# A change to a kernel

A Trainium2 kernel in raw Bass. Each change is traced through the code before it is run; then its result is given, and at the end why.

## The inputs

From the reference program:

~~~python
D_MODEL = 1024
BATCH = 1
SEQ = 256
DEPTH = 2
HEAD_DIM = 64
N_Q_HEADS = 8
N_KV_HEADS = 2
GQA_GROUP = N_Q_HEADS // N_KV_HEADS
ATTN_WIDTH = N_Q_HEADS * HEAD_DIM
KV_WIDTH = N_KV_HEADS * HEAD_DIM
QKV_COLS = ATTN_WIDTH + 2 * KV_WIDTH
CONV_WIDTH = D_MODEL - ATTN_WIDTH
IN_COLS = QKV_COLS + 3 * CONV_WIDTH
D_FF = 2752
BLOCK = 128
WINDOW = 128
N_BUCKETS = 32
MAX_DISTANCE = 128
GRID_W = 64
ROPE_THETA = 10000.0
SHORT_K = 3
HYENA_EMB = 33
HYENA_FILTER_WIDTH = 64
HYENA_MIN_DECAY = math.log(1e-2) / 0.3
HYENA_MAX_DECAY = math.log(1e-2) / 1.5
EPS = 1e-6
NEG_INF = -1e30
N_EVEN = (DEPTH + 1) // 2
N_ODD = DEPTH // 2
DEPTH_2 = 1
MEM_LEN = 256
LRU_WIDTH = 512
LRU_BLOCKS = 8
LRU_BLOCK = LRU_WIDTH // LRU_BLOCKS
CONV_WIDTH_2 = 4
LRU_C = 8.0
MLA_HEADS = 8
QK_NOPE = 64
QK_ROPE = 32
QK_HEAD = QK_NOPE + QK_ROPE
V_DIM = 64
Q_LORA = 256
KV_LORA = 128
MLA_WIDTH = MLA_HEADS * V_DIM
Q_BLOCK = 128
MIX_WIDTH = LRU_WIDTH + MLA_WIDTH
OFF_Y = LRU_WIDTH
MEM_HEADS = 4
def setup_inputs(seed=0):
    out = dict(first_inputs(seed))
    for name, value in second_inputs(seed + 1).items():
        if name != "x":
            out[name + "_2"] = value
    return out
def setup_inputs(seed=0):
    import zlib
    import numpy as np
    out = dict(_drawn_inputs(seed))
    spreads = {}
    factors = {'rel_table': 3.23,
     'norm_g': 3.282,
     'a_qk_g': 8.0,
     'a_sink': 8.0,
     'b_conv_b': 7.248,
     'c_qk_g': 8.0,
     'd_conv_b': 4.168,
     'd_f_b1': 4.389,
     'd_f_b2': 4.673,
     'd_f_b3': 3.906,
     'd_f_freq': 7.364,
     'lru_b_a_2': 64.0,
     'lru_b_i_2': 64.0,
     'q_a_norm_2': 2.679,
     'mla_q_norm_2': 3.827,
     'mla_k_norm_2': 2.885,
     'mem_attn_norm_2': 8.0,
     'mem_norm_2': 8.0,
     'mem_q_norm_2': 8.0,
     'mem_k_norm_2': 8.0,
     'ffn_conv_b_2': 64.0,
     'lru_conv_b_2': 3.65,
     'lru_out_norm_2': 4.334,
     'mla_out_norm_2': 4.944,
     'ffn_norm_2': 8.0}
    for name, (base, spread) in spreads.items():
        noise = np.random.default_rng([zlib.crc32(name.encode()), seed]).standard_normal(out[name].shape)
        drawn = base * np.exp(spread * noise) if base else spread * noise
        out[name] = __import__('jax').numpy.asarray(drawn.astype(out[name].dtype))
    for name, factor in factors.items():
        out[name] = (out[name] * factor).astype(out[name].dtype)
    return out
~~~

## The kernel

This version passes the check below. Parts that the changes do not touch are left out, as marked.

~~~python
import math
import numpy as np
import concourse.bass as bass
from concourse import mybir
ACT = mybir.ActivationFunctionType
ALU = mybir.AluOpType
AXX = mybir.AxisListType.X
F32 = mybir.dt.float32
F32R = mybir.dt.float32r
I32 = mybir.dt.int32
P = 128
S = 256
D = 1024
KD = D // P
HD = 64
# ... lines 16 to 23 stand in the diff
PADL, PADR = 3, 3
PW = S + PADL + PADR
NPROJ = 19
# ... lines 27 to 32 left out
def columns(spec):
    at, out = 0, {}
    for name, n in spec:
        out[name] = (at, n)
# ... lines 37 to 43 stand in the diff
    ("lru_norm", 4), ("mla_norm", 4), ("mem_attn_norm", 8), ("mem_norm", 8), ("memq_norm", 1),
    ("memk_norm", 1), ("ffn_norm", 8), ("fconv_w", 3 * 2 * NFF), ("fconv_b", 2 * NFF),
    ("eps", 1), ("inv", 1), ("halfpi", 1)])
CONST, N_CONST = columns([
    ("ones", P), ("ident", P), ("ind2", 8 * 16), ("ind1", 8 * 16), ("indt", 8 * P), ("swap", P), ("swap96", P), ("krsel", P),
    ("cf", 2 * S), ("sf", 2 * S), ("ci", 2 * S), ("si", 2 * S), ("cos", S), ("sin", S)])
# ... lines 50 to 65 stand in the diff
    def ffn(f):
        for c in range(NFF + 1):
            names = [("w1", f, c), ("w3", f, c)] if c < NFF else []
            names += [("w2", f, c - 1)] if c > 0 else []
            items.append((("ffn", f, c), UNIT * len(names)))
            units.extend((n, ("ffn", f, c), UNIT * k) for k, n in enumerate(names))
            if c in MODS_OF.get(f, {}):
                items.append((("mod", MODS_OF[f][c]), ITEM))
# ... lines 74 to 91 left out
ITEMS, UNITS = stream_plan()
# ... lines 93 to 106 left out
class Signals:
    def __init__(self, nc, known):
        self.nc, self.known, self.now, self.sems, self.found = nc, known, {}, {}, {}
# ... lines 110 to 113 left out
    def mark(self, family, *key, n=1):
        self.now[family] = self.now.get(family, 0) + n
        assert (family, key) not in self.found, (family, key)
        self.found[family, key] = self.now[family]
        return self.sem(family), n
    def at(self, family, *key):
# ... lines 120 to 126 stand in the diff
        return nc.alloc_sbuf_tensor(name, [P, cols], dt)
    ring = sb("ring", RING * ITEM)
    WH = sb("WH", PARTS * UNIT, F32R)
    WL = sb("WL", PARTS * UNIT, F32R)
    par, con = sb("par", N_PARAM), sb("con", N_CONST)
    def chunks(name, n, dt=F32):
        return sb(name, n * S, dt)[:, :].rearrange("p (c t) -> p c t", t=S)
# ... lines 134 to 146 stand in the diff
    hstd, hrstd = sb("hstd", S), sb("hrstd", S)
    att = sb("att", ITEM)
    pr = att[:, 0:1024].rearrange("p (a q k) -> p a q k", a=2, q=2)
    pt = att[:, 1024:2048].rearrange("p (a k q) -> p a k q", a=2, k=2)
    V = att[:, 2048:3072].rearrange("p (t n) -> p t n", t=2)
    small = sb("small", 25)
    rates = sb("rates", 48)
# ... lines 154 to 169 stand in the diff
        return par[0:rows, a:a + n]
    def cst(name, i=0, n=None, rows=P):
        a, w = CONST[name]
# ... lines 173 to 179 stand in the diff
    ones = cst("ones")
    ident = cst("ident")
    def slot(name):
        i = PLACE[name] % RING
        return ring[:, i * ITEM:i * ITEM + COLS[name]]
    def landed(name):
        if name[0] == "mod":
            k = MOD_SLOT[name[1]]
# ... lines 188 to 199 stand in the diff
        last = {}
        for u, (_, item, _) in enumerate(UNITS):
            if item == name:
                last[low_engine(u)] = (f"low_{low_engine(u)}", u)
        return list(last.values())
    def unit_used(u):
        name = UNITS[u][0]
        if name[0] in ("w1", "w3", "w2"):
            if name[0] == "w2" and name[2] == NFF - 1:
# ... lines 209 to 215 left out
    def raw(u):
        _, item, col = UNITS[u]
# ... lines 218 to 268 left out
    def head_sq(k, j):
        N = HEADS[k]
# ... lines 271 to 329 left out
    def att_read(a, c):
        return ("mixed" if a == "m" else "low_att"), a, c
    ROPE_ORDER = {"c": (4, 0, 5, 1, 2, 3), "mq": range(8), "mk": range(8)}
    CONV_BANK = (3, 2, 0, 3)
    with nc.Block() as block:
# ... lines 335 to 376 stand in the diff
                    sp.dma_start(memt, mem_d).then_inc(*mark("mem_in", n=16))
            for m in range(KD):
                sp.wait_ge(*at("x_added", "ffn4", m))
                sp.dma_start(out_d[:, m, :], X[:, m, :]).then_inc(*mark("out_stored", m, n=16))
            sp.wait_ge(*at("out_stored", KD - 1))
        @block.tensor
        def _(pe):
            reader = {}
            def take(b, *who):
# ... lines 386 to 408 stand in the diff
            def norm_pair(k, l):
                take(6, "stat_root", l)
# ... lines 411 to 421 left out
            def norm_follows(k):
                def between(j):
                    if j == 2:
                        take(6, "stat_root", k)
                    norm_sum_chunk(k, j - 2)
                return between
            def norm_end(k, first):
# ... lines 429 to 435 stand in the diff
                    b = bank[4 + c % 2]
                    take(4 + c % 2, *(("g32", f, c) if f < 4 else ("up_padded", c)))
                    if c == 0:
                        return first_up(b)
                    for a, u in enumerate(up_units(f, c)):
                        o = b[:, a * S:(a + 1) * S]
                        pe.wait_ge(*at("high", u))
                        for k in range(KD):
# ... lines 444 to 467 left out
                def down(c):
# ... lines 469 to 494 left out
                    for m in range(KD):
# ... lines 496 to 498 left out
                for c in range(NFF + 1):
                    if c < NFF:
# ... lines 501 to 508 stand in the diff
                        pe.matmul(bank[6][0:8, :], bst("rel_table", 32), bst("onehot", 32), start=True, stop=True)\
                            .then_inc(*mark("line_sum"))
                    if f == 2:
                        filter_step(c)
            def filter_step(c):
                if c in (2, 4, 6):
                    i = c // 2 - 1
                    take(6, "net_arg", i)
# ... lines 517 to 572 left out
            def head_sum(k):
                N = HEADS[k]
# ... lines 575 to 581 left out
            def head_spread(k):
                N = HEADS[k]
# ... lines 584 to 599 left out
            def attention(a, waits, between=lambda h: None):
                A = ATT[a]
# ... lines 602 to 611 left out
                def attend(h):
# ... lines 613 to 616 left out
                    pe.wait_ge(*at("turned", a, h))
# ... lines 618 to 623 left out
                for h in range(n):
# ... lines 625 to 633 left out
                        scores(h + 2)
                    if h > 0:
# ... lines 636 to 652 stand in the diff
                        head_spread(a)
                proj(f"win{l}", *norm_parts(("sub", l, 1)), between=between)
                if l == 0:
                    attention("a", lambda h: [("head_normed", "a", 5)])
                else:
                    for t in range(2):
                        take(4 + t, "z_copied", t)
# ... lines 660 to 704 left out
            pe.wait_ge(*landed(("mla", 0)))
# ... lines 706 to 711 left out
            pe.wait_ge(*landed(("lru", 0)))
# ... lines 713 to 764 left out
        def _(act):
            rstd_read, hstd_read = [], []
            sq_read, cursor = [], [0, 0]
            def split_to(last):
                while cursor[0] <= min(last, len(UNITS) - 1):
                    u = cursor[0]
                    act.wait_ge(*landed(UNITS[u][1]))
# ... lines 772 to 775 left out
            def load_table(func):
                act.activation(small[:, 24:25], prm("eps"), func).then_inc(*mark("table", cursor[1]))
# ... lines 778 to 783 left out
            def begin_squares(k):
                N = NORMS[k]
# ... lines 786 to 792 left out
            def root(k):
                N = NORMS[k]
# ... lines 795 to 802 left out
            def highs(k):
                N = NORMS[k]
                for c in range(N["n"]):
                    act.wait_ge(*at("scaled", k, c))
                    o = XH[:, N["at"] + c, :]
                    if N["shift"] is None:
                        ins = act.activation(o, norm_sq(k, c), ACT.Copy)
                    else:
                        ins = act.activation(o, norm_sq(k, c), ACT.Identity, bias=N["shift"][:, c:c + 1])
                    ins.then_inc(*mark("norm_high", k, c))
            def norm(k, waits):
                load_table(ACT.Sqrt)
                squares(k, waits)
                root(k)
                highs(k)
# ... lines 818 to 828 left out
            def ffn(f):
# ... lines 830 to 861 left out
            def filter_step(c):
# ... lines 863 to 866 left out
                if c in (12, 13):
# ... lines 868 to 871 left out
                    ins = act.activation(sq_f[:, a], h_dec[:, a], ACT.Square)
                    if a == 1:
                        ins.then_inc(*mark("filter_squared"))
                        sq_read.append(("knorm_sum",))
                if c == 16:
                    act.wait_ge(*at("knorm_sum"))
                    act.activation(knorm[:, 4:8], bank[6][:, 0:4], ACT.Sqrt, bias=prm("eps")).then_inc(*mark("knorm_root"))
                if 17 <= c < 21:
                    a, f = (c - 17) // 2, (c - 17) % 2
                    act.wait_ge(*at("spectrum_sum", a, f))
                    act.activation(KF[:, a, f, :], bank[6 + f], ACT.Copy).then_inc(*mark("spectrum", a, f))
# ... lines 883 to 912 left out
            def head_squares(k, waits):
                N = HEADS[k]
# ... lines 915 to 932 left out
            def attention(a, between=lambda h: None):
                A = ATT[a]
                n = len(A["heads"])
                def exps(h):
# ... lines 937 to 939 left out
                    if A["sink"]:
                        act.activation(small[:, 8 + 2 * (h % 2):10 + 2 * (h % 2)], small[:, 2 * (h % 2):2 * (h % 2) + 2],
                                       ACT.Exp, bias=prm("sink", h)).then_inc(*mark("sink_exped", a, h))
                    for t in range(2):
                        src = sc[:, h % 2, t, :] if A["sink"] else bank[4 + h % 2][:, t * S:(t + 1) * S]
                        last = act.activation(pr[:, h % 2, t, :], src, ACT.Exp, bias=small[:, 2 * (h % 2) + t:2 * (h % 2) + t + 1],
                                              scale=1.0 if A["sink"] else A["scale"],
                                              accum_out=small[:, 4 + 2 * (h % 2) + t:5 + 2 * (h % 2) + t])
# ... lines 948 to 956 left out
                for h in range(n):
# ... lines 958 to 962 left out
                    act.activation(pt[:, h % 2, :, :], bank[6 + h % 2].rearrange("p (u q) -> p u q", u=2), ACT.Copy)\
                        .then_inc(*mark("turned", a, h))
                    if h > 0:
                        leave(h - 1)
# ... lines 967 to 973 stand in the diff
                norm(("sub", l, 1), added(f"ffn{2 * l}"))
                name, a = f"win{l}", "ac"[l]
# ... lines 976 to 997 left out
            def gates(d):
                for g in range(2):
                    for c in range(4):
                        act.wait_ge(*at("lru_product", d, g, c))
                        act.activation(LRU[d]["R" if g == 0 else "I"][:, c, :], bank[c][:, 0:S], ACT.Sigmoid,
                                       bias=prm("l_ba" if g == 0 else "l_bi", 4 * d + c)).then_inc(*mark("lru_gate", d, g, c))
# ... lines 1004 to 1081 left out
        def _(pool):
            steps = [0]
            def step(ins):
                steps[0] += 1
                ins.then_inc(*mark("pool_step", steps[0]))
                pool.wait_ge(*at("pool_step", steps[0]))
            def pool_conv(o, t, src, first, taps, w, b, done):
                tap = lambda k: src[:, first + k:first + k + S]
                ins = pool.tensor_scalar(o, tap(0), w(0), b, ALU.mult, ALU.add)
                for k in range(1, taps):
                    step(ins)
                    step(pool.tensor_scalar(t, tap(k), w(k), None, ALU.mult))
                    ins = pool.tensor_tensor(o, o, t, ALU.add)
                ins.then_inc(*mark(*done))
                pool.wait_ge(*at(*done))
            for u, (name, _, _) in enumerate(UNITS):
# ... lines 1098 to 1127 left out
                        step(pool.tensor_tensor(h, h, LRU[1]["I"][:, c, :], ALU.add))
                        pool.tensor_tensor(gel[:, c, :], gel[:, c, :], h, ALU.mult).then_inc(*mark("lru_out", c))
                if name == ("w2", 2, 12):
                    pool.wait_ge(*at("filter_squared"))
                    pool.tensor_tensor(sq_f[:, 0], sq_f[:, 0], sq_f[:, 1], ALU.add).then_inc(*mark("filter_both"))
                    pool.wait_ge(*at("filter_both"))
                    pool.tensor_tensor(sq_f[:, 0, 0], sq_f[:, 0, 0], sq_f[:, 0, 1], ALU.add).then_inc(*mark("filter_power"))
        @block.vector
        def _(dve):
            steps, cursor = [0], [0]
            def link(ins):
                steps[0] += 1
                ins.then_inc(*mark("dve_step", steps[0]))
                dve.wait_ge(*at("dve_step", steps[0]))
# ... lines 1142 to 1155 left out
            def norm(k, between=None):
                norm_root(k)
                norm_parts_of(k, between)
            def norm_root(k):
                dve.wait_ge(*at("stat_root", k))
                link(dve.reciprocal(norm_rstd(k), norm_rstd(k)))
            def norm_parts_of(k, between=None):
                N = NORMS[k]
# ... lines 1164 to 1171 left out
            def norm_scale(k, chunks):
                N = NORMS[k]
# ... lines 1174 to 1177 left out
            def norm_lows(k):
                N = NORMS[k]
                for c in range(N["n"]):
                    dve.wait_ge(*at("norm_high", k, c))
                    sq, xl, xh = norm_sq(k, c), XL[:, N["at"] + c, :], XH[:, N["at"] + c, :].bitcast(F32)
                    if N["shift"] is None:
                        ins = dve.tensor_tensor(xl, sq, xh, ALU.subtract)
# ... lines 1185 to 1214 stand in the diff
                else:
                    ins = dve.scalar_tensor_tensor(X[:, m, :], src, gate[:, m:m + 1], X[:, m, :], ALU.mult, ALU.add)
                ins.then_inc(*mark("x_added", stage, m))
            def conv(o, src, first, taps, w, b, last=None):
                tap = lambda k: src[:, first + k:first + k + S]
                link(dve.tensor_scalar(o, tap(0), w(0), b, ALU.mult, ALU.add))
                for k in range(1, taps):
                    ins = dve.scalar_tensor_tensor(o, tap(k), w(k), o, ALU.mult, ALU.add)
                    if k < taps - 1 or last is None:
                        link(ins)
# ... lines 1225 to 1231 stand in the diff
                    dve.memset(small[:, 0:1], 0.0).then_inc(*mark("gu_pads"))
                for c in range(NFF):
                    if f == 4:
# ... lines 1235 to 1237 left out
                        for a in range(2):
                            col = a * NFF + c
# ... lines 1240 to 1251 left out
                    if c >= 2:
                        dve.wait_ge(*at("ffn_down", f, c - 2))
                    link(dve.tensor_copy(GH[:, c % 2, :], G32))
# ... lines 1255 to 1272 stand in the diff
                gate = None
                if f < 4:
                    dve.wait_ge(*at("ada_gate", f // 2, 2 * (f % 2)))
                    gate = adav[:, 3 * (f // 2) + 2 * (f % 2), 1, :]
                for m in range(KD):
                    dve.wait_ge(*at("ffn_out", f, m | 1))
                    add_x(f"ffn{f}", m, bank[m // 2][:, (m % 2) * S:(m % 2 + 1) * S], gate)
            def start_step(c):
                if c == 9:
                    dve.wait_ge(*at("line_sum"))
                    dve.wait_ge(*at("bias_in"))
                    dve.tensor_tensor(line, bank[6][0:8, :], bst("mask", 8), ALU.add).then_inc(*mark("line_ready"))
# ... lines 1285 to 1310 left out
            def filter_step(c):
# ... lines 1312 to 1319 left out
                if 8 <= c < 12:
                    a, t = (c - 8) // 2, c % 2
                    dve.wait_ge(*at("filter", a, t))
                    ins = dve.tensor_tensor(h_dec[:, a, t, :], bank[6 + t], fst("decay", 512 * t, 512), ALU.mult)
                    if a == 1 and t == 0:
                        link(ins)
                        ins = dve.memset(h_dec[0:1, 1, 0, :], 0.0)
                    ins.then_inc(*mark("decayed", a, t))
# ... lines 1328 to 1354 left out
            def split_conv(l, c):
                dve.tensor_copy(XH[:, 4 + c, :], MIX[:, 4 + c, :]).then_inc(*mark("high_conv", l, c))
                dve.wait_ge(*at("high_conv", l, c))
                dve.tensor_tensor(XL[:, 4 + c, :], MIX[:, 4 + c, :], XH[:, 4 + c, :].bitcast(F32), ALU.subtract)\
                    .then_inc(*mark("low_conv", l, c))
# ... lines 1360 to 1363 left out
            def head_scale(k):
                N = HEADS[k]
# ... lines 1366 to 1369 left out
            def rope(k):
                cos, sin, _, r = ROPES[k]
                order = ROPE_ORDER[k]
                for i, j in enumerate(order):
# ... lines 1374 to 1384 left out
                    dve.tensor_tensor(s, s, t, ALU.add).then_inc(*mark("rotated", k, j))
            def attention(a, between=lambda h: None):
                A = ATT[a]
# ... lines 1388 to 1391 left out
                def maxima(h):
                    dve.wait_ge(*at("scores", a, h))
                    if h >= 2:
                        dve.wait_ge(*at("exped", a, h - 2))
                    mx = small[:, 12 + 2 * (h % 2):14 + 2 * (h % 2)]
                    if A["sink"]:
                        for t in range(2):
                            ins = dve.scalar_tensor_tensor(sc[:, h % 2, t, :], bank[4 + h % 2][:, t * S:(t + 1) * S], A["scale"],
                                                           rel[:, h, P * (1 - t):P * (1 - t) + S], ALU.mult, ALU.add)
                        ins.then_inc(*mark("scored", a, h))
                        dve.wait_ge(*at("scored", a, h))
                        link(dve.tensor_reduce(mx, sc[:, h % 2], AXX, ALU.max))
                        ins = dve.tensor_scalar(neg(h), mx, prm("sink", h), -1.0, ALU.max, ALU.mult)
                    else:
                        link(dve.tensor_reduce(mx, bank[4 + h % 2].rearrange("p (q k) -> p q k", q=2), AXX, ALU.max))
                        ins = dve.tensor_scalar(neg(h), mx, -A["scale"], None, ALU.mult)
                    ins.then_inc(*mark("negmax", a, h))
                def low(c):
# ... lines 1410 to 1412 left out
                    dve.tensor_tensor(XL[:, c, :], bank[c % 4][:, 0:S], XH[:, c, :].bitcast(F32), ALU.subtract)\
                        .then_inc(*mark("low_att", a, c))
# ... lines 1415 to 1430 left out
                if per == 1:
                    low(n - 2)
# ... lines 1433 to 1447 stand in the diff
                else:
                    norm(("sub", 1, 0))
                ffn(2 * l)
                norm(("sub", l, 1))
                name = f"win{l}"
                if l == 0:
                    dve.wait_ge(*at("line_out"))
                    def gated_conv(j):
# ... lines 1456 to 1458 left out
                        link(dve.tensor_tensor(PR[:, 11 + c, body], PR[:, 11 + c, body], PR[:, j, body], ALU.mult))
                        o = MIX[:, 4 + c, :]
# ... lines 1461 to 1470 stand in the diff
                            head_scale("a")
                        if j >= 17:
# ... lines 1473 to 1482 left out
                else:
# ... lines 1484 to 1503 left out
                    def convolved(h):
                        if h < 2:
# ... lines 1506 to 1515 left out
                            dve.tensor_tensor(Y[:, 1, h, :], Y[:, 1, h, :], YT, ALU.add).then_inc(*mark("spectra_mult", h))
                        elif 3 <= h < 7:
# ... lines 1518 to 1521 left out
                            dve.scalar_tensor_tensor(X1[:, c, :], bank[CONV_BANK[c]][:, 0:S], knorm[:, c:c + 1],
                                                     X1[:, c, :], ALU.mult, ALU.add).then_inc(*mark("convolved", c))
# ... lines 1524 to 1548 left out
                link(dve.tensor_tensor(L["I"], L["I"], L["X"], ALU.mult))
# ... lines 1550 to 1559 left out
            for d in range(2):
# ... lines 1561 to 1563 left out
                dve.scalar_tensor_tensor(L["R"], L["X"], 1.0, L["R"], ALU.add, ALU.mult).then_inc(*mark("lru_var", d))
            head_scale("mk")
            rope("mk")
            def states(h):
                if 1 <= h < 5:
# ... lines 1569 to 1571 left out
                    for c in (2 * ((h - 1) % 2), 2 * ((h - 1) % 2) + 1):
# ... lines 1573 to 1575 left out
                        dve.tensor_tensor_scan(h_, a_, b_, 0.0, ALU.mult, ALU.add).then_inc(*mark("lru_state", d, c))
# ... lines 1577 to 1612 left out
def put(out, table, name, value, i=0):
    value = np.asarray(value)
    a = table[name][0] + i
    out[:value.shape[0], a:a + value.shape[1]] = value
def constants():
    con = np.zeros((P, N_CONST), np.float32)
    bi, fi = np.zeros((32, N_BIAS), np.float32), np.zeros((P, N_FILTER), np.float32)
# ... lines 1620 to 1648 left out
    rows = (np.arange(P) % 64) // 2
    put(con, CONST, "cos", np.cos(ang.astype(np.float64)).T[rows])
    put(con, CONST, "sin", np.sin(ang.astype(np.float64)).T[rows])
# ... lines 1652 to 1655 left out
    put(fi, FILTER, "z", z.T)
    deltas = np.abs(np.linspace(math.log(1e-2) / 0.3, math.log(1e-2) / 1.5, 512, dtype=np.float32))
    put(fi, FILTER, "decay", tiled(np.exp(-tt * deltas)))
    r = np.arange(511) - 255
    onehot = np.zeros((32, 512))
    onehot[t5_bucket(r), np.arange(511)] = 1
    put(bi, BIAS, "onehot", onehot)
    mask = np.full((8, 512), NEG_INF)
    mask[:, :511][:, np.abs(r) <= 128] = 0
    put(bi, BIAS, "mask", mask)
    return con, bi, fi
def feature_cols(a):
    return a.reshape(-1, P).T
def chunked(w, k=P, m=P):
    return w.reshape(w.shape[0] // k, k, w.shape[1] // m, m).transpose(1, 2, 0, 3)
def padded(w, rows, cols):
    return np.pad(w, ((0, rows - w.shape[0]), (0, cols - w.shape[1])))
def lay_out(i):
# ... lines 1674 to 1680 stand in the diff
        for k, what in enumerate(("qg", "kg")):
            put_p(f"{n}_{what}", np.tile(f[src][0, k], 2)[:, None])
    put_p("sink", np.tile(f["a_sink"][0], (P, 1)))
# ... lines 1684 to 1695 left out
    put_p("mk_norm", f["mla_k_norm_2"].T)
    put_p("eps", np.full((P, 1), EPS))
    put_p("halfpi", np.full((P, 1), math.pi / 2))
    inv = np.float32(10000.0) ** (-np.arange(0, 32, 2, dtype=np.float32) / np.float32(32))
    put_p("inv", np.concatenate([np.zeros(64, np.float32), inv, inv])[:, None])
    con, bi, fi = constants()
    put(bi, BIAS, "rel_table", f["rel_table"])
    for k in range(4):
# ... lines 1704 to 1712 stand in the diff
        c = padded(w2, F, D).reshape(NFF, P, D)
        for j in range(NFF + 1):
            rows = [a[:, j].reshape(P, -1), b[:, j].reshape(P, -1)] if j < NFF else []
            blocks["ffn", n, j] = np.concatenate(rows + ([c[j - 1]] if j else []), 1)
    def proj(name, w, per=3):
        a = chunked(w)
        for k in range(0, a.shape[1], per):
            blocks[name, k // per] = a[:, k:k + per]
# ... lines 1721 to 1743 left out
    blocks["wmv", 0], blocks["wmv", 1] = wv[:, :ITEM], wv[:, ITEM:]
    proj("wmq", f["w_mem_q_2"][0])
    proj("wmo", f["w_mem_o_2"][0], 6)
    ffn(4, f["w_up_2"][0][:, :NFF * P], f["w_up_2"][0][:, NFF * P:], f["w_down_2"][0])
    stream = np.zeros((len(ITEMS), P, ITEM), np.float32)
    for k, (name, n) in enumerate(ITEMS):
# ... lines 1750 to 1763 stand in the diff
        known = build(nc, *args, out, known)
    r = run_bass_kernel_spmd(nc, [{f"in_{n}": a for n, a in arrays.items()}], core_ids=[0])
    got = r.results[0]["out"]
    return np.ascontiguousarray(got.transpose(1, 0, 2).reshape(D, S).T)[None]
~~~

## The check

Each version is built for the chip and then run in the instruction-level simulator with its race detector on. The run must end, and the outputs must be finite and agree with the reference within bounds. A version can fail by a data race, a semaphore race, a deadlock, NaN or inf, wrong values, a read of memory that it has not written, or a refusal by the build. The simulator fills memory that was never written with NaN and refuses most reads of bytes that still belong to an earlier tile. The race detector takes semaphore waits and drains, with what follows from them, as order. Queue order serves between TensorE's matmuls and transposes, except in the row-tile case below; on another engine it does not order a compute instruction's write after an earlier compute instruction's read, whatever the distance. It also counts as data races, when nothing orders them, two engines on one PSUM bank and 32-partition quadrant, reads included; two matmuls from different row tiles of one tiling mode into one bank and quadrant; and two Pool instructions in which different Q7 cores both read or both write the same 16 partitions, the cores being counted from each operand's start partition. A wait on an engine's compute instruction covers its earlier compute instructions. Most reads of SBUF or PSUM bytes last written under another tensor's name are refused, padding included.

## Change 1, to the kernel above

~~~diff
--- before.py
+++ after.py
@@ -16,8 +16,8 @@
 NFF = 22
 UNIT = 8 * P
 ITEM = 3 * UNIT
-MOD_COLS = ITEM // KD
-MOD_ITEMS = 9 * D // MOD_COLS
+MOD_ROWS = ITEM // D
+MOD_ITEMS = 9 * D // (MOD_ROWS * P)
 RING = 3
 PARTS = 4
 HEAD_MODS = 6
@@ -37,7 +37,7 @@
         at += n
     return out, at
 PARAM, N_PARAM = columns([
-    ("c", 8), ("b_mod", 144), ("norm_g", 48), ("a_qg", 1), ("a_kg", 1), ("c_qg", 1), ("c_kg", 1),
+    ("b_mod", 144), ("norm_g", 48), ("a_qg", 1), ("a_kg", 1), ("c_qg", 1), ("c_kg", 1),
     ("sink", 8), ("bconv_w", 12), ("bconv_b", 4), ("dconv_w", 36), ("dconv_b", 12), ("skip", 4),
     ("f_b", 3), ("f_freq", 1), ("attn_norm", 8), ("lconv_w", 32), ("lconv_b", 8), ("l_ba", 8),
     ("l_bi", 8), ("l_lam", 8), ("qa_norm", 2), ("kva_norm", 1), ("mq_norm", 1), ("mk_norm", 1),
@@ -50,16 +50,25 @@
 BIAS, N_BIAS = columns([("rel_table", 8), ("onehot", 512), ("mask", 512)])
 FILTER, N_FILTER = columns([("z", S), ("w1", 64), ("w2", 64), ("w3", 64), ("w4", 1024), ("decay", 2 * 512)])
 def mod_plan():
-    slot = {i: i % 4 for i in range(20)}
+    slot = {i: i for i in range(HEAD_MODS)}
+    slot.update({i: i % 4 for i in range(HEAD_MODS, 20)})
     slot.update({20: 0, 21: 1})
-    slot.update({i: i % 4 for i in range(22, 36)})
-    slot.update({i: 2 + i % 2 for i in range(36, 48)})
-    ffns = {}
-    for f, (a, b) in enumerate([(HEAD_MODS, 20), (22, 36), (36, 48)]):
+    slot.update({i: i % 4 for i in range(22, 34)})
+    slot.update({i: 2 + i % 2 for i in range(34, 48)})
+    ffns, rows = {}, {}
+    for f, (a, b, late) in enumerate([(HEAD_MODS, 20, 1), (22, 34, 1), (34, 46, 0), (46, 48, 2)]):
         n = b - a
         ffns[f] = {(k * (NFF - 1)) // n: a + k for k in range(n)}
-    return slot, ffns, {3: 20, 6: 21}
-MOD_SLOT, MODS_OF, WIN_MODS = mod_plan()
+        for c, i in ffns[f].items():
+            for r in range(MOD_ROWS):
+                h = 2 * c + late + r
+                rows.setdefault((f, h // 2, h % 2), []).append((i, r))
+    win = {3: 20, 6: 21}
+    for j, i in win.items():
+        for r in range(MOD_ROWS):
+            rows.setdefault(("win0", j + r), []).append((i, r))
+    return slot, ffns, rows, win
+MOD_SLOT, MODS_OF, MOD_ROW_AT, WIN_MODS = mod_plan()
 def stream_plan():
     items = [(("mod", i), ITEM) for i in range(HEAD_MODS)]
     units = []
@@ -120,7 +129,7 @@
         if self.known is not None:
             return self.sem(family), self.known[family, key]
         return self.sem(family), 1
-def build(nc, stream, param_d, const_d, bias_d, filter_d, x_d, mem_d, pos_d, out_d, known):
+def build(nc, stream, param_d, const_d, bias_d, filter_d, x_d, mem_d, pos_d, c_d, out_d, known):
     sig = Signals(nc, known)
     mark, at = sig.mark, sig.at
     def sb(name, cols, dt=F32):
@@ -134,13 +143,14 @@
     X = chunks("X", KD)
     XH, XL = chunks("XH", KD, F32R), chunks("XL", KD, F32R)
     SQ = chunks("SQ", KD)
-    MIX = chunks("MIX", KD)
+    kf_mix = sb("kf_mix", 2 * 2 * 512 + KD * S)[:, :]
+    kf_flat, mix_flat = kf_mix[:, 0:2048], kf_mix[:, 2048:4096]
+    KF = kf_flat.rearrange("p (a f c) -> p a f c", a=2, f=2)
+    MIX = mix_flat.rearrange("p (c t) -> p c t", t=S)
     PR = sb("PR", NPROJ * PW)[:, :].rearrange("p (c t) -> p c t", t=PW)
     pr_flat = PR.rearrange("p c t -> p (c t)")
     scr = sb("scr", 2 * ITEM)
-    KF = sb("KF", 2 * 2 * 512)[:, :].rearrange("p (a f c) -> p a f c", a=2, f=2)
-    knorm, cond = sb("knorm", 8), sb("cond", 8)
-    acc_mod = sb("acc_mod", 2 * MOD_COLS)[:, :].rearrange("p (a n) -> p a n", a=2)
+    knorm, cond = sb("knorm", 8), sb("cond", D)
     modv = sb("modv", 144)
     adav = sb("adav", 2 * 3 * 16)[:, :].rearrange("p (i k c) -> p i k c", k=2, c=8)
     SG, GH, GL = chunks("SG", 2), chunks("GH", 2, F32R), chunks("GL", 2, F32R)
@@ -154,16 +164,15 @@
     tmp = chunks("tmp", 2)
     G32 = tmp[:, 1, :]
     mrope = chunks("mrope", 2)
-    rel_rows_d = nc.dram_tensor("rel_rows", [P, 8 * 512], F32)
+    rel_line_d = nc.dram_tensor("rel_line", [8, 512], F32)
     bank = [nc.alloc_psum_tensor(f"bank{b}", [P, 512], F32)[:, :] for b in range(8)]
-    mod_slots = [scr[:, 0:ITEM], scr[:, ITEM:2 * ITEM], pr_flat[:, 0:ITEM], att[:, :]]
+    mod_slots = [scr[:, 0:ITEM], scr[:, ITEM:2 * ITEM], pr_flat[:, 0:ITEM], att[:, :], kf_mix[:, 0:ITEM],
+                 ring[:, (RING - 1) * ITEM:RING * ITEM]]
     rel = scr[:, ITEM:2 * ITEM].rearrange("p (h m) -> p h m", m=384)
     sc = scr[:, 0:1024].rearrange("p (a q k) -> p a q k", a=2, q=2)
     MK = scr[:, 2048:3072].rearrange("p (c t) -> p c t", t=S)
-    mix_flat = MIX.rearrange("p c t -> p (c t)")
-    line = mix_flat[0:8, N_BIAS:N_BIAS + 512]
-    posi = mix_flat[:, N_BIAS + 512:N_BIAS + 512 + S].bitcast(I32)
-    kf_flat = KF.rearrange("p a f c -> p (a f c)")
+    line = kf_flat[0:8, N_BIAS:N_BIAS + 512]
+    posi = kf_flat[:, N_BIAS + 512:N_BIAS + 512 + S].bitcast(I32)
     lat = kf_flat[:, 0:3 * S].rearrange("p (c t) -> p c t", t=S)
     def prm(name, i=0, n=1, rows=P):
         a = PARAM[name][0] + i
@@ -173,7 +182,7 @@
         return con[0:rows, a + i:a + i + (w if n is None else n)]
     def bst(name, rows=P):
         a, w = BIAS[name]
-        return mix_flat[0:rows, a:a + w]
+        return kf_flat[0:rows, a:a + w]
     def fst(name, i=0, n=None, rows=P):
         a, w = FILTER[name]
         return scr[0:rows, a + i:a + i + (w if n is None else n)]
@@ -188,12 +197,6 @@
             return sig.sem(f"mod_landed{k}"), 16 * sum(MOD_SLOT[i] == k for i in range(name[1] + 1))
         i = PLACE[name]
         return sig.sem(f"slot_landed{i % RING}"), 16 * (i // RING + 1)
-    def on_pe(i):
-        return i in (0, 3)
-    def mod_bank(i):
-        return i if i < HEAD_MODS else 7
-    def mod_read(i):
-        return ("mod_summed" if on_pe(i) else "mod_acc"), i
     def item_read(name):
         if name[0] in ("lru", "mla"):
             return [("lru_product", 1, 1, 3) if name[0] == "lru" else ("v_product", 1)]
@@ -335,42 +338,45 @@
         @block.sync
         def _(sp):
             sp.dma_start(par[:, :], param_d).then_inc(*mark("par_in", n=16))
+            sp.dma_start(cond[:, :], c_d.partition_broadcast(P)).then_inc(*mark("c_in", n=16))
             sp.dma_start(con[:, 0:2 * P], const_d[:, 0:2 * P]).then_inc(*mark("ones_in", n=16))
             for name, n in ITEMS:
                 if name[0] == "mod":
                     i = name[1]
                     k = MOD_SLOT[i]
                     for p in [p for p in range(i) if MOD_SLOT[p] == k][-1:]:
-                        sp.wait_ge(*at(*mod_read(p)))
+                        sp.wait_ge(*at("mod_read", p))
                     if i == MODS_OF[1][0]:
                         sp.wait_ge(*at("low_att", "a", 3))
                         sp.wait_ge(*at("low_conv", 0, 3))
                     sp.dma_start(mod_slots[k], stream[ITEM_AT[name], :, 0:n]).then_inc(sig.sem(f"mod_landed{k}"), 16)
                 else:
                     i = PLACE[name]
+                    if i == RING - 1:
+                        sp.wait_ge(*at("mod_read", HEAD_MODS - 1))
                     if i >= RING:
                         for w in item_read(WEIGHTS[i - RING]):
                             sp.wait_ge(*at(*w))
                     sp.dma_start(slot(name), stream[ITEM_AT[name], :, 0:n])\
                         .then_inc(sig.sem(f"slot_landed{i % RING}"), 16)
-                if name == ("ffn", 0, 0):
+                if name == ("ffn", 0, 3):
                     sp.dma_start(con[:, 2 * P:N_CONST], const_d[:, 2 * P:N_CONST]).then_inc(*mark("con_in", n=16))
                 if name == ("mod", 1):
                     sp.dma_start(X, x_d).then_inc(*mark("x_in", n=16))
-                if name == ("ffn", 0, 1):
-                    sp.dma_start(mix_flat[0:32, 0:N_BIAS], bias_d).then_inc(*mark("bias_in", n=16))
+                if name == ("ffn", 0, 2):
+                    sp.wait_ge(*at("mod_read", 4))
+                    sp.dma_start(kf_flat[0:32, 0:N_BIAS], bias_d).then_inc(*mark("bias_in", n=16))
                     sp.dma_start(posi, pos_d.partition_broadcast(P)).then_inc(*mark("pos_in", n=16))
-                if name == ("ffn", 0, 12):
+                if name == ("ffn", 0, 14):
                     sp.wait_ge(*at("line_ready"))
-                    sp.dma_start(rel_rows_d.ap().rearrange("p (h m) -> h p m", h=8),
-                                 line.unsqueeze(1).to_broadcast([8, P, 512])).then_inc(*mark("line_out", n=16))
+                    sp.dma_start(rel_line_d.ap(), line).then_inc(*mark("line_out", n=16))
                 if name == ("win0", 6):
-                    sp.wait_ge(*at("mod_acc", WIN_MODS[6]))
+                    sp.wait_ge(*at("mod_read", WIN_MODS[6]))
                     sp.wait_ge(*at("line_out"))
-                    skew = bass.AP(rel_rows_d, P - 1, [[8 * 512 - 1, P], [512, 8], [1, 384]])
+                    skew = bass.AP(rel_line_d, P - 1, [[-1, P], [512, 8], [1, 384]])
                     sp.dma_start(rel, skew).then_inc(*mark("rel_in", n=16))
                 if name == ("ffn", 2, 1):
-                    sp.wait_ge(*at("mod_acc", MODS_OF[2][0] - 1))
+                    sp.wait_ge(*at("mod_read", MODS_OF[2][0] - 1))
                     sp.dma_start(scr[:, 0:N_FILTER], filter_d).then_inc(*mark("filter_in", n=16))
                 if name == ("wout2", 2):
                     sp.wait_ge(*at("lru_out", 3))
@@ -386,23 +392,6 @@
                 if b in reader:
                     pe.wait_ge(*at(*reader[b]))
                 reader[b] = who
-            def mod_sum(i):
-                b = bank[mod_bank(i)]
-                take(mod_bank(i), "mod_added", i)
-                if on_pe(i):
-                    w = mod_slots[MOD_SLOT[i]].rearrange("p (k n) -> p k n", k=KD)
-                    pe.wait_ge(*landed(("mod", i)))
-                    pe.wait_ge(*at("cond"))
-                    for j in range(3):
-                        for k in range(KD):
-                            last = pe.matmul(b[:, j:j + 1], w[:, k, j * P:(j + 1) * P], cond[:, k:k + 1],
-                                             start=(k == 0), stop=(k == KD - 1))
-                else:
-                    pe.wait_ge(*at("mod_acc", i))
-                    for j in range(3):
-                        last = pe.matmul(b[:, j:j + 1], acc_mod[:, i % 2, j * P:(j + 1) * P], ones[:, 0:1],
-                                         start=True, stop=True)
-                last.then_inc(*mark("mod_summed", i))
             def norm(k):
                 take(6, "stat_root", k)
                 norm_sum(k)
@@ -429,7 +418,6 @@
                 for c in range(first, KD):
                     norm_sum_chunk(k, c)
             def ffn(f):
-                mods = MODS_OF.get(f, {})
                 key = ("sub", f // 2, 2 * (f % 2)) if f < 4 else "ffn2"
                 follows = (("sub", 0, 1), ("sub", 1, 0), ("sub", 1, 1), "attn2", None)[f]
                 def up(c):
@@ -501,8 +489,6 @@
                         up(c)
                     if c > 0:
                         down(c - 1)
-                    if c - 2 in mods:
-                        mod_sum(mods[c - 2])
                     if f == 0 and c == 8:
                         pe.wait_ge(*at("bias_in"))
                         take(6, "line_ready")
@@ -636,17 +622,13 @@
                         attend(h - 1)
                 attend(n - 1)
             pe.wait_ge(*at("ones_in"))
-            for i in range(HEAD_MODS):
-                mod_sum(i)
-                if i == 1:
-                    norm(("sub", 0, 0))
-            pe.wait_ge(*at("con_in"))
+            norm(("sub", 0, 0))
             for l in range(2):
                 ffn(2 * l)
                 a = "ac"[l]
                 def between(j):
-                    if l == 0 and j - 3 in WIN_MODS:
-                        mod_sum(WIN_MODS[j - 3])
+                    if l == 0 and j == 8:
+                        pe.wait_ge(*at("con_in"))
                     if j == 8:
                         head_sum(a)
                     if j == 11:
@@ -967,7 +949,8 @@
                     between(h)
                 leave(n - 1)
             act.wait_ge(*at("par_in"))
-            act.activation(cond[:, :], prm("c", 0, 8), ACT.Silu).then_inc(*mark("cond"))
+            act.wait_ge(*at("c_in"))
+            act.activation(cond[:, :], cond[:, :], ACT.Silu).then_inc(*mark("cond"))
             for l in range(2):
                 norm(("sub", l, 0), (lambda c: [("x_in",)]) if l == 0 else added("ffn1"))
                 ffn(2 * l)
@@ -1185,30 +1168,31 @@
                     else:
                         ins = dve.scalar_tensor_tensor(xl, sq, N["shift"][:, c:c + 1], xh, ALU.add, ALU.subtract)
                     ins.then_inc(*mark("norm_low", k, c))
-            def mod_add(i):
-                dve.wait_ge(*at("mod_summed", i))
-                dve.tensor_tensor(modv[:, 3 * i:3 * i + 3], bank[mod_bank(i)][:, 0:3], prm("b_mod", 3 * i, 3), ALU.add)\
-                    .then_inc(*mark("mod_added", i))
+            def mod_row(i, r):
+                w = mod_slots[MOD_SLOT[i]][:, r * D:(r + 1) * D]
+                col = MOD_ROWS * i + r
+                if r == 0:
+                    dve.wait_ge(*landed(("mod", i)))
+                ins = dve.tensor_tensor_reduce(w, w, cond[:, :], 1.0, prm("b_mod", col), ALU.mult, ALU.add,
+                                               accum_out=modv[:, col:col + 1])
+                if r == MOD_ROWS - 1:
+                    ins.then_inc(*mark("mod_read", i))
+                    mod_done(i)
+            def mod_done(i):
                 if i in in_done:
                     l, k = in_done[i]
-                    dve.wait_ge(*at("mod_added", i))
+                    dve.wait_ge(*at("mod_read", i))
                     dve.scalar_tensor_tensor(adav[:, 3 * l + k, 0, :], mod_cols(l, k, 1), 1.0,
                                              prm("norm_g", (3 * l + k) * 8, 8), ALU.add, ALU.mult)\
                         .then_inc(*mark("ada_in", l, k))
                 if i in gate_done:
                     l, k = gate_done[i]
-                    dve.wait_ge(*at("mod_added", i))
+                    dve.wait_ge(*at("mod_read", i))
                     dve.tensor_scalar(adav[:, 3 * l + k, 1, :], mod_cols(l, k, 2), 1.0 if k == 1 else 0.5, None, ALU.mult)\
                         .then_inc(*mark("ada_gate", l, k))
-            def mod_acc(i):
-                w = mod_slots[MOD_SLOT[i]].rearrange("p (k n) -> p k n", k=KD)
-                a = acc_mod[:, i % 2, :]
-                dve.wait_ge(*landed(("mod", i)))
-                link(dve.tensor_scalar(a, w[:, 0, :], cond[:, 0:1], None, ALU.mult))
-                for k in range(1, KD - 1):
-                    link(dve.scalar_tensor_tensor(a, w[:, k, :], cond[:, k:k + 1], a, ALU.mult, ALU.add))
-                dve.scalar_tensor_tensor(a, w[:, KD - 1, :], cond[:, KD - 1:KD], a, ALU.mult, ALU.add)\
-                    .then_inc(*mark("mod_acc", i))
+            def mod_rows(*where):
+                for i, r in MOD_ROW_AT.get(where, []):
+                    mod_row(i, r)
             def add_x(stage, m, src, gate):
                 if gate is None:
                     ins = dve.tensor_tensor(X[:, m, :], src, X[:, m, :], ALU.add)
@@ -1225,7 +1209,6 @@
                     else:
                         ins.then_inc(*mark(*last))
             def ffn(f):
-                mods = MODS_OF.get(f, {})
                 split_to(up_units(f, 0)[1])
                 if f == 4:
                     link(dve.memset(gu[:, :, :, :], 0.0))
@@ -1255,18 +1238,14 @@
                     dve.tensor_tensor(GL[:, c % 2, :], G32, GH[:, c % 2, :].bitcast(F32), ALU.subtract)\
                         .then_inc(*mark("gated", f, c))
                     split_to(up_units(f, c)[1] + PARTS)
-                    if c - 2 in mods:
-                        mod_add(mods[c - 2])
-                    if c in mods:
-                        mod_acc(mods[c])
+                    mod_rows(f, c, 0)
                     if f == 0:
                         start_step(c)
                     if f == 2:
                         filter_step(c)
                     if c > 0:
                         split_to(UNIT_AT["w2", f, c - 1] + PARTS)
-                if NFF - 2 in mods:
-                    mod_add(mods[NFF - 2])
+                    mod_rows(f, c, 1)
                 if f in (0, 2):
                     link(dve.memset(PR[:, :, 0:PADL], 0.0))
                     link(dve.memset(PR[:, :, PADL + S:PW], 0.0))
@@ -1433,15 +1412,11 @@
                 low(n // per - 1)
             dve.wait_ge(*at("par_in"))
             dve.wait_ge(*at("cond"))
-            for i in (1, 2):
-                mod_acc(i)
-            for i in range(3):
-                mod_add(i)
-            norm_root(("sub", 0, 0))
-            for i in (4, 5):
-                mod_acc(i)
-            for i in (3, 4, 5):
-                mod_add(i)
+            for i in range(HEAD_MODS):
+                for r in range(MOD_ROWS):
+                    mod_row(i, r)
+                if i == 2:
+                    norm_root(("sub", 0, 0))
             for l in range(2):
                 if l == 0:
                     norm_parts_of(("sub", 0, 0))
@@ -1461,10 +1436,7 @@
                         conv(o, PR[:, 11 + c, :], PADL - 1, 3, lambda k: prm("bconv_w", 4 * k + c), prm("bconv_b", c))
                         link(dve.tensor_tensor(o, o, PR[:, 7 + c, body], ALU.mult))
                     def between(j):
-                        if j in WIN_MODS:
-                            mod_acc(WIN_MODS[j])
-                        if j - 4 in WIN_MODS:
-                            mod_add(WIN_MODS[j - 4])
+                        mod_rows("win0", j)
                         if j == 10:
                             head_inverse("a")
                         if j == 12:
@@ -1674,7 +1646,6 @@
     f = {k: np.asarray(v) for k, v in i.items()}
     par = np.zeros((P, N_PARAM), np.float32)
     put_p = lambda name, v, at=0: put(par, PARAM, name, v, at)
-    put_p("c", feature_cols(f["c"]))
     put_p("b_mod", feature_cols(f["b_mod"]))
     put_p("norm_g", feature_cols(f["norm_g"]))
     for n, src in (("a", "a_qk_g"), ("c", "c_qk_g")):
@@ -1704,9 +1675,9 @@
         put(fi, FILTER, f"w{k + 1}", f[f"d_f_w{k + 1}"][0])
     blocks = {}
     for l in range(2):
-        m = f["w_mod"][l].reshape(KD, P, MOD_ITEMS, MOD_COLS).transpose(1, 2, 0, 3)
+        m = f["w_mod"][l].T.reshape(MOD_ITEMS, MOD_ROWS, P, D).transpose(0, 2, 1, 3)
         for k in range(MOD_ITEMS):
-            blocks["mod", MOD_ITEMS * l + k] = m[:, k]
+            blocks["mod", MOD_ITEMS * l + k] = m[k]
     def ffn(n, w1, w3, w2):
         F = NFF * P
         a, b = chunked(padded(w1, D, F)), chunked(padded(w3, D, F))
@@ -1750,14 +1721,14 @@
         stream[k, :, :n] = blocks[name].reshape(P, n)
     turned = lambda a: np.ascontiguousarray(a[0].T.reshape(KD, P, S).transpose(1, 0, 2))
     return {"stream": stream, "params": par, "consts": con, "bias": bi, "filter": fi, "x": turned(f["x"]),
-            "mem": turned(f["mem_2"]), "positions": f["positions_2"]}
+            "mem": turned(f["mem_2"]), "positions": f["positions_2"], "c": f["c"]}
 def kernel(**inputs):
     import concourse.bacc as bacc
     from concourse.bass_utils import run_bass_kernel_spmd
     arrays = lay_out(inputs)
     known = None
     for _ in range(2):
-        nc = bacc.Bacc("TRN2", target_bir_lowering=False, num_devices=1)
+        nc = bacc.Bacc("TRN2", target_bir_lowering=False, num_devices=1, dynamic_dma_scratch_size=4096)
         args = [nc.dram_tensor(f"in_{n}", a.shape, mybir.dt.from_np(a.dtype), kind="ExternalInput").ap()
                 for n, a in arrays.items()]
         out = nc.dram_tensor("out", (P, KD, S), F32, kind="ExternalOutput").ap()
~~~

### Trace

1. The diff, in order:
- Constants: MOD_ROWS = 3, MOD_ITEMS = 24; PARAM loses "c".
- `mod_plan`: six head slots; items 22 to 33 in ffn 1, 34 to 45 in ffn 2, 46 and 47 in ffn 3; a row table.
- `build` gains `c_d`. KF and MIX share `kf_mix`; `cond` becomes [P, 1024]; `acc_mod` goes.
- `rel_line` replaces `rel_rows`. Slot 4 is `kf_mix`, slot 5 the last ring slot. `line`, `posi` and the bias table move to `kf_flat`.
- SP: new `c_in`, waits on `mod_read`, and moved DMAs for con, bias and line.
- PE: all mod matmuls go (banks 0 to 5 and 7); the `con_in` wait moves to j == 8 of win0.
- ACT: Silu over the broadcast `cond`.
- DVE: `tensor_tensor_reduce` rows into `modv`.
- Host: transposed mod weights and input c; a smaller DMA scratch.

2. Layout of a mod item. `w_mod[l].T` is [9216, 1024]. Its reshape to (24, 3, 128, 1024) and transpose to (0, 2, 1, 3) puts output row (3i+r)*128+p on partition p at columns r*1024 to r*1024+1023. `mod_row` reads that slice against `cond` and adds `prm("b_mod", 3i+r)`. Item 0 fills columns 0 to 2, item 24 columns 72 to 74, and item 47 columns 141 to 143. This agrees with the 144-column `b_mod`.

3. Engine and memory legality. `w`, `cond`, the pointer scalar and `accum_out` are all SBUF fp32, starting at partition 0. The Vector page's condition on SBUF inputs starting in different quadrants is therefore not met. Each element of `w` is written over itself. Is `cond` written first? ACT waits `c_in`, and DVE waits `cond`. Closed.

4. Head slots. `kf_mix` has 4096 columns and slot 4 takes 0 to 3071. Bias waits `mod_read` 4 before it writes 0 to 1031. `line` is 1032 to 1543 and `posi` is 1544 to 1799, all inside 2048. Slot 5 covers ring place 2, and `if i == RING - 1: sp.wait_ge(*at("mod_read", HEAD_MODS - 1))` guards it. DVE reads the six head mods without waiting for any ffn weight, so no cycle forms.

5. Is every row visited? ffn 0 uses c = 0,1,3,4,6,7,9,10,12,13,15,16,18,19. Item 6 has h = 1,2,3 and item 19 has h = 39,40,41, so (20,1) is its last row. Item 45 has h = 38,39,40. Item 46 has 2,3,4, and item 47 has 22,23,24. Items 20 and 21 use j = 3,4,5 and 6,7,8. All fit. Gate (1,2) needs columns 136 to 143, and item 47 finishes at (12,0) of ffn 3, before `add_x`.

6. Can slot reuse lock SP? In ffn 2 the item at c = 8 is 39, and its predecessor 37 is finished at (6,0). DVE there needs only item c+1 through `split_to(up_units(f, c)[1] + PARTS)`. At c = 15 item 43 needs 41, finished at (13,0). In ffn 0, mod 19 needs item 15, finished at c = 14. No cycle. `line_out` after ffn 0,14 waits for DVE step 9, which does not depend on it.

7. The skewed read. Its address is 127-p+512h+m. The minimum is 0, the maximum 127+3584+383 = 4094, inside 4096. It gives the element that the old 128-row copy gave. The DMA waits `line_out`. DVE still waits `line_out` in layer 0, before later KF use. Closed.

8. The constants arrive later. PE needs `ind2` and the other tables first in `head_sum` at j == 8, and the new `con_in` wait precedes it. The printed norm sums need `ones`, under `ones_in`. The removed mod matmuls released `modv`, which DVE now writes itself.

9. DVE reuse of PR after ffn 2: does the pad memset follow an unfenced read? Item 44 ends at (18,0), and the link on the `GH` copy at c = 19 waits for it. Closed.

10. Items 46 and 47 are the first mod loads after attention "c". `MOD_SLOT[46]` = 2 is `pr_flat[:, 0:ITEM]`, that is PR columns 0 to 3071, eleven chunks of 262 and part of the twelfth. What holds this DMA back? SP waits `mod_read` 44, from ffn 2. The extra waits on `low_att` and `low_conv` stand only under `if i == MODS_OF[1][0]`, item 22. No counterpart names "c" or layer 1.

11. Could the ring wait for ("ffn", 3, 0) serve? With `proj`'s default of three units an item, eight wout1 units make three items, and RING = 3 gives `item_read(("wout1", 0))`. That returns `low_…` marks: its raw weights have been split into WH and WL. It says nothing of wout1's matmuls. With PARTS = 4, unit 2 of wout1 reuses the place of the second last win1 unit. So the split can finish before attention "c" and the `convolved` work. Layer 0 has the same shape, and there the guard on `low_att` "a" and `low_conv` 0 is explicit.

12. Who uses PR then? Layer 1's projections land in PR as in layer 0, and attention and convolution read them after win1. The exact `split_to` positions and the PR users of layer 1 are in lines left out. If ACT or DVE split wout1,0 only after attention, that would order the DMA. Nothing printed does so. The DMA page says semaphore waits are made by the issuing sequencer, so queue position alone does not hold item 46's DMA behind layer 1's compute reads of PR.

13. Item 47 goes to `att` after ("ffn", 3, 10). Reaching that place needs ffn 3 units to be split and used, which is after attention. It is safe; item 46 is the exposed one.

14. Weighing: layout, row coverage, slots 4 and 5, the skew and the progress of SP all close. Item 46's load into PR, with no wait for layer 1's readers, stays open and would most likely be reported as a DMA write racing reads or writes of PR. The hidden split positions are the only thing that could close it. A data race is the forecast.

Verdict before the run: it fails with a data race (chance of passing: 36 in 100).

### Result

The version was refused by the build.

~~~text
ValueError: I-185: neuron-cc cannot compile the DMA traced at kernel.py:377. Its source access pattern on rel_line is [[-1, 128], [512, 8], [1, 384]] ([step, count] in elements, after Bass reshaped it to match the other side), starting at element 127. Dim 0 has a step of -1, and only a later dim may step backwards through DRAM. Issue one DMA for each step of dim 0, or copy in forward order and reorder afterwards (a matmul with a flipped identity reverses the partitions of finite values).
  line 1736, in kernel: r = run_bass_kernel_spmd(nc, [{f"in_{n}": a for n, a in arrays.items()}], core_ids=[0])
~~~

## Trying a fix

The message refuses the source pattern [[-1, 128], [512, 8], [1, 384]] on rel_line, starting at element 127. That is the changed line `skew = bass.AP(rel_line_d, P - 1, [[-1, P], [512, 8], [1, 384]])`. Partition p must start one element earlier than partition p - 1, and with a single stored line that makes dim 0 step by -1. Step 7 checked only bounds and values. Before the change, each partition had its own 4096-element copy, so 8 * 512 - 1 = 4095 moved forward and gave the same element. A repair has to supply a forward dim 0. The 128-row table does so with one store and one load; 128 separate loads would also do, but need new completion counting. No other printed pattern steps backwards.

~~~diff
--- before.py
+++ after.py
@@ -165,5 +165,5 @@
     G32 = tmp[:, 1, :]
     mrope = chunks("mrope", 2)
-    rel_line_d = nc.dram_tensor("rel_line", [8, 512], F32)
+    rel_rows_d = nc.dram_tensor("rel_rows", [P, 8 * 512], F32)
     bank = [nc.alloc_psum_tensor(f"bank{b}", [P, 512], F32)[:, :] for b in range(8)]
     mod_slots = [scr[:, 0:ITEM], scr[:, ITEM:2 * ITEM], pr_flat[:, 0:ITEM], att[:, :], kf_mix[:, 0:ITEM],
@@ -370,9 +370,10 @@
                 if name == ("ffn", 0, 14):
                     sp.wait_ge(*at("line_ready"))
-                    sp.dma_start(rel_line_d.ap(), line).then_inc(*mark("line_out", n=16))
+                    sp.dma_start(rel_rows_d.ap().rearrange("p (h m) -> h p m", h=8),
+                                 line.unsqueeze(1).to_broadcast([8, P, 512])).then_inc(*mark("line_out", n=16))
                 if name == ("win0", 6):
                     sp.wait_ge(*at("mod_read", WIN_MODS[6]))
                     sp.wait_ge(*at("line_out"))
-                    skew = bass.AP(rel_line_d, P - 1, [[-1, P], [512, 8], [1, 384]])
+                    skew = bass.AP(rel_rows_d, P - 1, [[8 * 512 - 1, P], [512, 8], [1, 384]])
                     sp.dma_start(rel, skew).then_inc(*mark("rel_in", n=16))
                 if name == ("ffn", 2, 1):
~~~

The skew now steps forward by 4095, and its last element is 127*4095 + 127 + 3584 + 383 = 524159, inside 524288. `line_out` still orders store before load and releases `kf_flat`. SBUF use is unchanged. The refusal came before any simulation, so it may hide another fault: item 46 enters PR under `mod_read` 44 alone, with no printed wait for layer 1's readers. That race is a serious risk and holds the chance down. Chance of passing: 42 in 100.

The patched version failed with a data race.

~~~text
RaceCondition: Single-core race (core 0)
WRITE(PR) without proper synchronization with prior op READ(PR) which is PE instruction #6084, but this WRITE is only synchronized with PE instructions through #6052. The current op is SDMA packets on HWDGE queue of SP (qSPDynamicHW) engines 0,1,2,3,4,5,6,7,8,9,10,11,12,13,14,15 (#146 on engine 0).
Prior Instruction I-7617 :  PE Matmult out=[dt.float32@bank4_set+256:[[512, 128], [1, 256]]] in=[dt.float32@PR_set+1051:[[4978, 64], [1, 256]], dt.float32@PR_set+393:[[4978, 64], [1, 128]]] start_tensor_calc=True stop_tensor_calc=True tile_size=(64, 128) tile_position=(0, 0)  update:S[scores]++1
[cut]
~~~

### A second try, on top of the first

The first fault is gone: the build accepted the skew, and the run shows a second fault that the refusal hid. An SP DMA writes PR while its order reaches only PE instruction #6052. The matmul I-7617, PE #6084, still reads PR at 1051 and 393, that is 4 * 262 + 3 and 262 + 3 + 128. Both lie in the 3072 columns of slot 2. It updates `scores`. The rest is cut. Steps 10 to 12 found this: item 46, moved into ffn 3, likely is the write, since it waits only for `mod_read` 44 and its weight item's place in the ring, while attention "c" likely issues the matmul. Item 22 has the needed waits, on `low_att` "a" and `low_conv` 0. The repair has to supply layer 1's pair at the same place, before the DMA is issued.

~~~diff
--- before.py
+++ after.py
@@ -347,7 +347,8 @@
                     for p in [p for p in range(i) if MOD_SLOT[p] == k][-1:]:
                         sp.wait_ge(*at("mod_read", p))
-                    if i == MODS_OF[1][0]:
-                        sp.wait_ge(*at("low_att", "a", 3))
-                        sp.wait_ge(*at("low_conv", 0, 3))
+                    for l in range(2):
+                        if i == MODS_OF[2 * l + 1][0]:
+                            sp.wait_ge(*at("low_att", "ac"[l], 3))
+                            sp.wait_ge(*at("low_conv", l, 3))
                     sp.dma_start(mod_slots[k], stream[ITEM_AT[name], :, 0:n]).then_inc(sig.sem(f"mod_landed{k}"), 16)
                 else:
~~~

The last `low_att` of "c" follows its score matmuls through the softmax and the head products, and `low_conv` 1, 3 follows the last convolution output. The pair should therefore cover the PR readers of layer 1. Both marks come before wout1 can finish, and ("ffn", 3, 0) is already issued, so SP should not lock. Risks left are a missing mark key in left-out lines, an early split that needs ("ffn", 3, 1), or a further hidden fault. Chance of passing: 80 in 100.

The patched version passed the check.

The pass confirms both patches together, not on a chip. The 128-row table and the new waits on `low_att` and `low_conv` cure the faults, but the single stored line and the overlap of item 46's load with attention "c" are given up. Neither new wait was tested alone; the `low_conv` 1, 3 mark and the reading of the matmul as attention "c" rest on left-out lines. The first cause says "checked only bounds and values"; step 7 also checked the `line_out` wait.

## Why change 1 failed

The first rule comes from the build's message: dim 0 of a DMA source in DRAM may not step backwards. The 128 stored copies protected the old skew, because each partition also moved on by a whole row.

The second rule is that a DMA may overwrite SBUF that compute instructions read earlier only after a wait or an explicit drain that covers those readers. Before the change items 36 to 47 were all loaded in ffn 2, so no mod load entered PR after layer 1's projections.

On a chip. The build refuses this version, so no program exists and nothing reaches a chip.

The trace in hindsight. Step 7 went wrong. It ended "Closed" after testing bounds, values and waits, but not whether a DMA source may have a negative step in dim 0. The diff shows it: `[8 * 512 - 1, P]` became `[-1, P]`, the sign of the dim that gives the partitions. Step 3 tested legality for the new DVE instruction only. Step 14 repeated the error when it counted the skew among the points that "all close", and the verdict therefore forecast a data race where the build refused the kernel.

Steps 10 to 12 suspected a second fault, and the first try's run bears it out: with the skew repaired, a DMA write to PR raced a matmul's read. The patched version makes item 46 wait for layer 1's `low_att` and `low_conv`, and it passes. The race was real, but a build refusal comes before any race, so it could not be the first failure. The recounts of rows, slots and columns in steps 2, 4, 5, 6 and 10 hold.

To carry over. When a DMA access pattern over DRAM is rewritten, as here where a replicated buffer was collapsed under a skewed read, check the sign of dim 0's step as well as bounds and values: this build refuses a backward dim 0 through DRAM. When a load moves to a later phase, check that its waits cover the earlier readers and writers of its buffer in that phase.
